# A change to a kernel

A Trainium2 kernel in Tile for eight cores. Each change is traced through the code before it is run; then its result is given, and at the end why.

## The inputs

From the reference program:

~~~python
D_MODEL = 1024
BATCH = 1
SEQ = 512
DEPTH = 1
CHUNK = 64
D_MIX = D_MODEL
HEAD_DIM = 64
ATT_HEADS = (D_MIX // 2) // HEAD_DIM
ATT_KV_HEADS = 2
ATT_GROUP = ATT_HEADS // ATT_KV_HEADS
D_ATT = ATT_HEADS * HEAD_DIM
D_KV = ATT_KV_HEADS * HEAD_DIM
WINDOW = 128
WINDOW_CHUNKS = WINDOW // CHUNK
ROPE_THETA = 10000.0
D_LRU = D_MIX - D_ATT
LRU_BLOCKS = 8
LRU_BLOCK_DIM = D_LRU // LRU_BLOCKS
CONV_WIDTH = 4
LRU_C = 8.0
D_IN_PROJ = D_ATT + 2 * D_KV + 2 * D_LRU
MEM_TOKENS = 256
MEM_HEADS = 4
MEM_HEAD_DIM = D_MODEL // MEM_HEADS
N_GROUPS = 4
EXPERTS_PER_GROUP = 4
N_EXPERTS = N_GROUPS * EXPERTS_PER_GROUP
TOP_K = 2
D_EXPERT = D_MODEL // 2
DEEPNORM_ALPHA = (2.0 * DEPTH) ** 0.25
DEEPNORM_BETA = (8.0 * DEPTH) ** -0.25
LN_EPS = 1e-5
NEG_INF = -1e30
kernel_name = "hybrid_swa_sink_rglru_hmoe_deepnorm"
~~~

The reference program's inputs, by name, type and shape, before any split over the cores:

~~~text
x: bfloat16 [1, 512, 1024]
mem: bfloat16 [1, 256, 1024]
ln_in_g: bfloat16 [1024]
ln_in_b: bfloat16 [1024]
w_in: bfloat16 [1, 1024, 1792]
attn_sink: bfloat16 [1, 8]
conv_w: bfloat16 [1, 4, 512]
conv_b: bfloat16 [1, 512]
w_rgate: bfloat16 [1, 8, 64, 64]
b_rgate: bfloat16 [1, 512]
w_igate: bfloat16 [1, 8, 64, 64]
b_igate: bfloat16 [1, 512]
lru_lambda: bfloat16 [1, 512]
norm_attn_g: bfloat16 [1, 512]
norm_lru_g: bfloat16 [1, 512]
w_out: bfloat16 [1, 1024, 1024]
ln1_g: bfloat16 [1, 1024]
ln1_b: bfloat16 [1, 1024]
wq_mem: bfloat16 [1, 1024, 1024]
wk_mem: bfloat16 [1, 1024, 1024]
wv_mem: bfloat16 [1, 1024, 1024]
wo_mem: bfloat16 [1, 1024, 1024]
ln2_g: bfloat16 [1, 1024]
ln2_b: bfloat16 [1, 1024]
w_router_group: bfloat16 [1, 1024, 4]
b_router_group: bfloat16 [1, 4]
w_router_expert: bfloat16 [1, 4, 1024, 4]
b_router_expert: bfloat16 [1, 4, 4]
w_gate_e: bfloat16 [1, 16, 1024, 512]
w_up_e: bfloat16 [1, 16, 1024, 512]
w_down_e: bfloat16 [1, 16, 512, 1024]
ln3_g: bfloat16 [1, 1024]
ln3_b: bfloat16 [1, 1024]
~~~

## The kernel

This version passes the check below. Parts that the changes do not touch are left out, as marked.

~~~python
import numpy as np
from concourse import mybir
import concourse.bass as bass
F32 = mybir.dt.float32
BF = mybir.dt.bfloat16
I32 = mybir.dt.int32
FH = mybir.dt.float16
AF = mybir.ActivationFunctionType
ALU = mybir.AluOpType
AX = mybir.AxisListType
ALPHA = 2.0 ** 0.25
EPS = 1e-5
C8 = ("core_a", "core_b", "hbm")
RG = [list(range(8))]
def input_shard_spec():
    return {
        "conv_w": (None, None, C8),
        "conv_b": (None, C8),
        "w_rgate": (None, C8, None, None),
        "b_rgate": (None, C8),
        "w_igate": (None, C8, None, None),
        "b_igate": (None, C8),
# ... lines 23 to 44 left out
def kernel(tc, ins, outs):
    nc = tc.nc
    V, S, G, T, SP = nc.vector, nc.scalar, nc.gpsimd, nc.tensor, nc.sync
# ... lines 48 to 51 left out
    def tt(eng, o, a, b, op):
        eng.tensor_tensor(out=o, in0=a, in1=b, op=op)
    with tc.sbuf_pool(name="sb", bufs=1) as sb:
        cur = [sb]
        def til(shape, dt, name):
            return cur[0].tile(shape, dt, name=name)
        def ptil(shape, dt, name):
            return sb.tile(shape, dt, name=name)
        stage1 = tc.sbuf_pool(name="sb1", bufs=1)
        pid = SP.partition_id()
        cur[0] = stage1.__enter__()
# ... lines 63 to 69 left out
        S.dma_start(out=csta[:], in_=csta_d[:, :])
        S.dma_start(out=veca[0:8, :], in_=ins["ln_in_g"].rearrange("(k p) -> k p", p=128))
        S.dma_start(out=veca[8:16, :], in_=ins["ln_in_b"].rearrange("(k p) -> k p", p=128))
# ... lines 73 to 89 left out
        G.dma_start(out=vecl[0:4, :].rearrange("a (h n) -> a h n", h=2), in_=ins["conv_w"][0].unsqueeze(1).broadcast_to([4, 2, 64]))
        for i, n in enumerate(["conv_b", "b_rgate", "b_igate", "lru_lambda"]):
            G.dma_start(out=vecl[4 + i:5 + i, :].rearrange("a (h n) -> a h n", h=2), in_=ins[n][:, :].unsqueeze(1).broadcast_to([1, 2, 64]))
        G.dma_start(out=sinkb[:], in_=ins["attn_sink"][:, :].broadcast_to([128, 1]))
        def vec_loads(names):
            for n in names:
                if n == "ng":
                    G.dma_start(out=vecs[32:40, 0:64], in_=ins["norm_attn_g"][0].rearrange("(k p) -> k p", p=64))
                    G.dma_start(out=vecs[32:40, 64:128], in_=ins["norm_lru_g"][0].rearrange("(k p) -> k p", p=64))
                else:
                    i = ["ln1_g", "ln1_b", "ln2_g", "ln2_b", "ln3_g", "ln3_b"].index(n)
                    G.dma_start(out=vecs[8 * i:8 * i + 8, :], in_=ins[n][0].rearrange("(k p) -> k p", p=128))
# ... lines 102 to 104 left out
        wge = ptil([128, 2, 8, 512], BF, "wge")
        wue = ptil([128, 2, 8, 512], BF, "wue")
# ... lines 107 to 116 left out
        wout = ptil([128, 8, 1024], BF, "wout")
# ... lines 118 to 130 left out
        V.tensor_copy(out=idb[:], in_=idf)
# ... lines 132 to 142 left out
        zerob = ptil([128, 128], BF, "zerob")
# ... lines 144 to 168 left out
        ms = til([128, 4, 2], F32, "ms")
# ... lines 170 to 188 left out
        with tc.psum_pool(name="ps1", bufs=1) as ps:
            def pst(shape, dt, name, tag=None, bufs=1):
                return ps.tile(shape, dt, name=name, tag=tag or name, bufs=bufs)
            ET = mybir.EngineType
            with tc.manual_schedule(engines={ET.PE, ET.Activation, ET.DVE, ET.Pool}):
                def xtr(j):
                    tp = pst([128, 8, 128], BF, "tp", tag="tp", bufs=2)
                    for k in range(8):
                        T.transpose(tp[:, k, :], xs[:, j, 128 * k:128 * k + 128], idb[:])
                    for h in range(2):
                        S.copy(xT[:, 4 * h:4 * h + 4, 128 * j:128 * j + 128], tp[:, 4 * h:4 * h + 4, :])
                bst = til([128, 4, 2, 6], F32, "bst")
                def stats(j):
                    for h in range(2):
                        V.bn_stats(out=bst[:, j, h, :], in_=xs[:, j, 512 * h:512 * h + 512])
                    V.bn_aggr(out=ms[:, j, :], in_=bst[:, j, :, :].rearrange("p a b -> p (a b)"))
                def wh(k, a, b):
                    if k % 2:
                        S.activation(whi[:, k, a:b], w[:, k, a:b], AF.Copy, scale=vT[:, k:k + 1])
                    else:
                        V.tensor_scalar(out=whi[:, k, a:b], in0=w[:, k, a:b], scalar1=vT[:, k:k + 1], scalar2=None, op0=ALU.mult)
                def wl(k, a, b):
                    V.scalar_tensor_tensor(out=wlo[:, k, a:b], in0=w[:, k, a:b], scalar=vT[:, k:k + 1], in1=whi[:, k, a:b], op0=ALU.mult, op1=ALU.subtract)
                wps = pst([128, 512], F32, "wps", tag="qp2")
                def warm(n):
                    for i in range(n):
                        T.matmul(wps[:], onesb[:], zw[:], start=True, stop=True)
# ... lines 216 to 258 left out
                def bcast512(i, name):
                    o = pst([128, 512], F32, name, tag="tp", bufs=2)
                    for j in range(4):
                        T.matmul(o[:, 128 * j:128 * j + 128], ms9[:, j, i, 0:1].broadcast_to([128, 128]), idb[:], start=True, stop=False)
                        T.matmul(o[:, 128 * j:128 * j + 128], ms9[:, j, i, 2:3].broadcast_to([128, 128]), idb[:], start=False, stop=True)
                    return o
# ... lines 265 to 279 left out
                def qproj(j, tag):
                    o = pst([128, 192], F32, "qpj", tag=tag)
                    for k in range(8):
                        T.matmul(o[:], xT[:, k, 128 * j:128 * j + 128], whi[:, k, 0:192], start=(k == 0), stop=False)
                    for k in range(8):
                        T.matmul(o[:], xT[:, k, 128 * j:128 * j + 128], wlo[:, k, 0:192], start=False, stop=False)
                    T.matmul(o[:], msT[:, 128 * j:128 * j + 128], cb6[:, 0:192], start=False, stop=True)
                    S.activation(qkv[:, j, :], o[:], AF.Copy, scale=rstd[:, j:j + 1])
                qproj(0, "qp0")
                H = 256
# ... lines 290 to 313 left out
                PT = til([128, 4, 128], F32, "PT")
                def rope(hf):
# ... lines 316 to 327 left out
                    if hf:
                        G.tensor_copy(out=ve[64:128, 2:4, :], in_=qkv[64:128, 1:3, 128:192])
                    else:
                        G.tensor_copy(out=ve[64:128, 1, :], in_=qkv[64:128, 0, 128:192])
                def heads(hf):
                    cs = slice(256 * hf, 256 * hf + 256)
                    tr = [pst([64, 256], F32, "tr", tag=t_, bufs=b_) for t_, b_ in (("qp%d" % (1 + hf), 1), ("tp", 2))]
                    for i in (1, 0):
                        for j in range(2):
                            T.transpose(tr[i][:, 128 * j:128 * j + 128], qk[:, 2 * hf + j, i, :], idf)
                    V.tensor_copy(out=kT[:, cs], in_=tr[1][:])
                    S.copy(qT[:, cs], tr[0][:])
                sps = {}
                def score_mm(hf):
                    sp = pst([128, 2, 128], F32, "sp", tag="qp0" if hf else "gx")
                    sps[hf] = sp
                    if hf == 0:
                        V.memset(sp[0:64, 0, 64:128], -1e30)
                    for c in range(4 * hf, 4 * hf + 4):
                        j = c // 2 - 2 * hf
                        qc = qT[:, 64 * c:64 * c + 64]
                        if c % 2:
                            T.matmul(sp[64:128, j, :], qc, kT[:, 64 * c - 64:64 * c + 64], start=True, stop=True)
                        else:
                            T.matmul(sp[0:64, j, 0:64], qc, kT[:, 64 * c:64 * c + 64], start=True, stop=True)
                            if c:
                                T.matmul(sp[0:64, j, 64:128], qc, kT[:, 64 * c - 64:64 * c], start=True, stop=True)
                def score_max(hf):
                    nm = til([128, 2], F32, "nm%d" % hf)
                    V.reduce_max(out=nm[:], in_=sps[hf][:], axis=AX.X)
                    V.tensor_scalar(out=nm[:], in0=nm[:], scalar1=-0.125, scalar2=nsink[:, 0:1], op0=ALU.mult, op1=ALU.min)
                    return nm
                def score_exp(hf, nm):
                    sp = sps[hf]
                    pp = til([128, 2, 128], F32, "pp%d" % hf)
                    den = til([128, 2], F32, "den%d" % hf)
                    es = til([128, 2], F32, "es%d" % hf)
                    S.activation(es[:], nm[:], AF.Exp, bias=nsink[:, 1:2])
                    for j in range(2):
                        S.activation(pp[:, j, :], sp[:, j, :], AF.Exp, scale=0.125, bias=nm[:, j:j + 1], accum_out=den[:, j:j + 1])
                    return pp, den, es
                def probs(hf, st):
                    pp, den, es = st
                    tt(V, den[:], den[:], es[:], ALU.add)
                    V.reciprocal(out=den[:], in_=den[:])
                    for j in range(2):
                        V.tensor_scalar(out=pp[:, j, :], in0=pp[:, j, :], scalar1=den[:, j:j + 1], scalar2=None, op0=ALU.mult)
                def pv_t(hf, st):
                    pp = st[0]
                    ptp = pst([128, 2, 128], F32, "ptp", tag="qp%d" % (1 + hf))
                    for j in range(2):
                        T.transpose(ptp[:, j, :], pp[:, j, :], idf)
                    S.copy(PT[:, 2 * hf:2 * hf + 2, :], ptp[:])
                def pv(hf):
                    yp = pst([64, 256], F32, "yp", tag="qp0" if hf else "gx")
                    for c in range(4 * hf, 4 * hf + 4):
                        j = c // 2
                        vv = qkv[:, j, 128:192] if c % 2 else ve[:, j, :]
                        T.matmul(yp[:, 64 * c - 256 * hf:64 * c + 64 - 256 * hf], vv, PT[:, j, 64 * (c % 2):64 * (c % 2) + 64], start=True, stop=True)
                    S.copy(yT[0:64, 256 * hf:256 * hf + 256], yp[:])
                V.tensor_scalar(out=nsink[:, 0:1], in0=sinkb[:], scalar1=-1.0, scalar2=None, op0=ALU.mult)
                V.tensor_copy(out=nsink[:, 1:2], in_=sinkb[:])
# ... lines 390 to 393 left out
                ip = pst([128, H], F32, "ip", tag="small", bufs=2)
                for g, dst in enumerate((rp, ip)):
                    for x_, hl in ((xch, 0), (xcl, 1)):
                        for h in range(2):
                            q = slice(64 * h, 64 * h + 64)
                            T.matmul(dst[q, :], wri[q, g, :], x_[q, :], start=(hl == 0), stop=(hl == 1), skip_group_check=True)
                av = til([128, H], F32, "av")
                ti = til([128, H], F32, "ti")
# ... lines 402 to 415 left out
                nmp = bcast512(0, "nmp")
                S.copy(nmb[:], nmp[:])
                S.activation(spc[:, 6:7], om[:, 0:1], AF.Exp)
                score_mm(0)
# ... lines 420 to 432 left out
                def mtr(q):
                    tp = pst([128, 2, 256], BF, "tpm", tag=("tp" if q // 2 else "small"), bufs=2)
                    for kk in range(2):
                        for j in range(2):
                            T.transpose(tp[:, kk, 128 * j:128 * j + 128], mem[:, j, 128 * (2 * q + kk):128 * (2 * q + kk) + 128], idb[:])
                    mtps[q] = tp
                def mte(q):
                    if q == 3:
                        V.tensor_copy(out=memT[:, 2 * q:2 * q + 2, :], in_=mtps[q][:])
                    else:
                        S.copy(memT[:, 2 * q:2 * q + 2, :], mtps[q][:])
                hh = til([128, H], F32, "hh")
                hi = til([128, 1], F32, "hinit")
# ... lines 446 to 475 left out
                V.memset(wrs[:, :, 40:41], 1.0 / 1024)
                with tc.collective(replica_groups=RG, shared_outs=[yr[:]], sems=1) as cc:
                    inc0 = cc.remote_dma_broadcast_einops(yr[:], yT[:].rearrange("p (s f) -> p s f", s=8), remote_sem=cc.sems[0], rearrange="R p S f -> S p R f")
                    cc.wait_inc(cc.sems[0], inc0, acquire=[yr[:]])
                G.tensor_copy(out=wr[0:1, 0, :], in_=yr[0:1, 0, 0:20])
                SP.dma_start(out=wr[:, :, 0:4], in_=ins["w_router_group"][0].rearrange("(k p) n -> p k n", p=128))
                for g in range(4):
                    SP.dma_start(out=wr[:, :, 4 + 4 * g:8 + 4 * g], in_=ins["w_router_expert"][0, g].rearrange("(k p) n -> p k n", p=128))
                V.tensor_copy(out=idh[:], in_=idf)
                V.tensor_copy(out=utri[:].rearrange("p (a b) -> p a b", a=2), in_=cstb[0:64, 256:320].unsqueeze(1).broadcast_to([64, 2, 64]))
                V.tensor_copy(out=iot[:], in_=cstb[:, 320:384])
                V.tensor_scalar(out=ga1[:], in0=vT[:, 16:32], scalar1=ALPHA, scalar2=None, op0=ALU.mult)
        stage1.__exit__(None, None, None)
        stage2 = tc.sbuf_pool(name="sb2", bufs=1, reuse_waits="tile")
        cur[0] = stage2.__enter__()
        xdt = [cur[0].tile([128, 8, 8, 32], BF, name="xd%d" % j, tag="xd%d" % j) for j in range(3)]
        xgt = [til([128, 8, 8, 32], BF, "xg%d" % j) for j in range(3)]
        xdt.append(xdt[2])
        xgt.append(xgt[2])
        xd = [t[:] for t in xdt]
        xg = [t[:] for t in xgt]
        yst = [til([128, 2, 1024], BF, "ys%d" % j) for j in range(3)]
        ys = [yst[0][:], yst[1][:], yst[2][:], yst[2][:]]
        ybt2 = til([128, 2, 1024], BF, "ybt2")
        Sg = [til([128, 2, 64], BF, "Sg%d" % j) for j in range(4)]
        def b64(ap2):
            return ap2.unsqueeze(2).broadcast_to([128, ap2.shape[1], 64])
        def bm(ap2, n=8):
            return ap2.unsqueeze(1).broadcast_to([128, n, 64])
        id64 = csta[0:64, 0:64]
        HS = [slice(0, 4), slice(4, 8)]
        ALLM = {ET.PE, ET.Activation, ET.DVE, ET.Pool}
        with tc.psum_pool(name="ps2", bufs=1, reuse_waits="tile") as ps:
            def pst(shape, dt, name, tag=None, bufs=1):
                return ps.tile(shape, dt, name=name, tag=tag or name, bufs=bufs)
            def proj(banks, wt, parts, tail=None):
                st_ = [True, True]
                def mm(m, k, p):
                    h = m // 4
                    T.matmul(banks[h][:, m % 4, :], wt[:, k, 128 * m:128 * m + 128], p[:, k, :], start=st_[h], stop=False, skip_group_check=True)
                    st_[h] = False
                for p in parts:
                    for k in range(4):
                        for m in range(8):
                            mm(m, k, p)
                yield
                for h in range(2):
                    for m in range(4 * h, 4 * h + 4):
                        for p in parts:
                            for k in range(4, 8):
                                mm(m, k, p)
                    yield
            with tc.manual_schedule(engines=ALLM):
                sq = cur[0].tile([128, 8, 64], BF, name="sq", tag="tH1")
                yg = cur[0].tile([128, 8, 64], F32, name="yg", tag="tB")
                y32 = cur[0].tile([128, 8, 64], F32, name="y32", tag="tA")
                yh = cur[0].tile([128, 8, 64], BF, name="yh", tag="tF")
                yl = cur[0].tile([128, 8, 64], BF, name="yl", tag="tG1")
                rsp = pst([64, 2], F32, "rsp", tag="st")
                S.activation(sq[:, HS[0]], yr[:, HS[0]], AF.Square)
                tt(V, sq[:, HS[1]], yr[:, HS[1]], yr[:, HS[1]], ALU.mult)
                for k in range(8):
                    T.matmul(rsp[:], sq[:, k, :], rones[:], start=(k == 0), stop=(k == 7))
                S.copy(kv[:], kvp[:])
                rme = til([64, 2], F32, "rme")
                V.tensor_scalar(out=rme[:], in0=rsp[:], scalar1=EPS, scalar2=None, op0=ALU.add)
                tt(G, rme[:], rme[:], hf5[0:64, 4:6], ALU.pow)
                tt(V, yg[:], yr[:], b64(vT[:, 48:56]), ALU.mult)
                with tc.collective(replica_groups=RG, shared_outs=[kvall[:]], sems=1) as cc:
                    inc1 = cc.remote_dma_broadcast_einops(kvall[:], kv[:], remote_sem=cc.sems[0], repeat="R p f -> S p R f")
                    for t_ in (wge[0:1, 0, 0, 0:1], wge[0:1, 1, 0, 0:1], wue[0:1, 0, 0, 0:1], wue[0:1, 1, 0, 0:1], wde[0:1, 0, 0, 0:1], wde[0:1, 1, 0, 0:1]):
                        G.tensor_copy(out=t_, in_=kv[0:1, 0:1])
                    cc.wait_inc(cc.sems[0], inc1, acquire=[kvall[:]])
                for e in range(2):
                    SP.dma_start(out=wge[:, e], in_=ins["w_gate_e"][0, bass.ds(pid + 8 * e, 1)].rearrange("o (k p) n -> p (o k) n", p=128))
                    SP.dma_start(out=wue[:, e], in_=ins["w_up_e"][0, bass.ds(pid + 8 * e, 1)].rearrange("o (k p) n -> p (o k) n", p=128))
                    SP.dma_start(out=wde[:, e], in_=ins["w_down_e"][0, bass.ds(pid + 8 * e, 1)].rearrange("o (k p) n -> p (o k) n", p=128))
                wp0 = pst([128, 512], F32, "wp0", tag="U", bufs=2)
                def warm1(n):
                    for i in range(n):
                        T.matmul(wp0[:], onesb[:], wout[:, i % 8, 0:512], start=True, stop=True)
                warm1(3)
                rmb = pst([128, 64], F32, "rmb", tag="st")
                for h in range(2):
                    T.matmul(rmb[64 * h:64 * h + 64, :], rme[:, h:h + 1].broadcast_to([64, 64]), id64, start=True, stop=True)
                warm1(2)
                for h in range(2):
                    tt(V, y32[:, HS[h]], yg[:, HS[h]], bm(rmb[:], 4), ALU.mult)
                    S.copy(yh[:, HS[h]], y32[:, HS[h]])
                for h in range(2):
                    tt(V, yl[:, HS[h]], y32[:, HS[h]], yh[:, HS[h]], ALU.subtract)
                def wscale(dst, c):
                    tt(V, wtmp[:], wr[:], vT[:, c:c + 8].unsqueeze(2).broadcast_to([128, 8, 20]), ALU.mult)
                    V.tensor_copy(out=dst[:, :, 0:20], in_=wtmp[:])
                    tt(V, dst[:, :, 20:40], wtmp[:], dst[:, :, 0:20], ALU.subtract)
                z1 = cur[0].tile([128, 8, 64], F32, name="z1", tag="tC")
                z1g = cur[0].tile([128, 8, 66], FH, name="z1g")
# ... lines 573 to 577 left out
                V.tensor_copy(out=z1g[:, :, 64:66], in_=vT[:, 16:32].rearrange("p (t k) -> p k t", t=2))
                it = proj(mp, wout, (yh, yl))
                next(it)
                for h in range(2):
                    next(it)
                    tt(V, z1[:, HS[h]], mp[h][:], x0a[:, HS[h]], ALU.add)
                    tt(V, z1g[:, HS[h], 0:64], z1[:, HS[h]], b64(vT[:, 16:24])[:, HS[h]], ALU.mult)
                    S.copy(z1h[:, HS[h]], z1[:, HS[h]])
                    if h:
                        tt(V, sqz[:, HS[h]], z1[:, HS[h]], z1[:, HS[h]], ALU.mult)
                    else:
                        S.activation(sqz[:, HS[h]], z1[:, HS[h]], AF.Square)
                list(it)
                def tstats(dst, z, sqt):
                    for k in range(8):
                        T.matmul(dst[:, 0:1], z[:, k, :], onesq[:], start=(k == 0), stop=False, skip_group_check=True)
                        T.matmul(dst[:, 1:2], sqt[:, k, :], onesb[:, 0:1], start=False, stop=False, skip_group_check=True)
                def tsmall(r4, stp):
                    n = r4.shape[0]
                    V.tensor_scalar(out=r4[:, 0:1], in0=stp[:, 0:1], scalar1=-1.0, scalar2=None, op0=ALU.mult)
                    V.scalar_tensor_tensor(out=r4[:, 3:4], in0=stp[:, 0:1], scalar=1.0, in1=r4[:, 0:1], op0=ALU.mult, op1=ALU.mult)
                    V.scalar_tensor_tensor(out=r4[:, 3:4], in0=stp[:, 1:2], scalar=EPS, in1=r4[:, 3:4], op0=ALU.add, op1=ALU.add)
                    tt(G, r4[:, 2:3], r4[:, 3:4], hf5[0:n, 4:5], ALU.pow)
                q2p = [pst([128, 4, 66], F32, "q2p", tag="U", bufs=2) for _ in range(2)]
                it = proj(q2p, wq, (z1g,))
                next(it)
                stp = pst([64, 2], F32, "stp", tag="st")
                tstats(stp, z1h, sqz)
                s4 = til([64, 4], F32, "s4")
# ... lines 607 to 611 left out
                def csums(h):
                    if h:
                        V.tensor_copy(out=cqs[:, HS[h]], in_=q2p[h][:, :, 64:66])
                    else:
                        S.copy(cqs[:, HS[h]], q2p[h][:, :, 64:66])
                    o = pst([2, 512], FH, "cbp", tag="mp", bufs=2)
                    cbp.append(o)
                    for m in range(4):
                        T.transpose(o[:, 128 * m:128 * m + 128], cqs[:, 4 * h + m, :], idh[:])
# ... lines 621 to 623 left out
                csums(0)
                S.copy(cbq[:, 0:512], cbp[0][:])
                csums(1)
                wscale(wrb, 40)
                S.copy(cbq[:, 512:768], cbp[1][:, 0:256])
                V.tensor_copy(out=cbq[:, 768:1024], in_=cbp[1][:, 256:512])
                rowp = pst([2, 64], F32, "rowp", tag="p2t")
                bcp = pst([128, 2, 64], F32, "bcp", tag="G", bufs=2)
                T.matmul(rowp[:], s4[:, 0:2], id64, start=True, stop=True)
                for i in range(2):
                    T.matmul(bcp[:, i, :], s4[:, 2 * i:2 * i + 1].broadcast_to([64, 128]), id64, start=True, stop=True)
                r2 = til([2, 64], FH, "r2")
                S.copy(r2[:], rowp[:])
                bcs = til([128, 2, 64], F32, "bcs")
                S.copy(bcs[:], bcp[:])
                q2 = til([128, 8, 64], FH, "q2")
                for h in range(2):
                    for m in range(4):
                        T.matmul(q2p[h][:, m, 0:64], cbq[:, 128 * (4 * h + m):128 * (4 * h + m) + 128], r2[:], start=False, stop=True, skip_group_check=True)
                    tt(V, q2[:, HS[h]], q2p[h][:, :, 0:64], bm(bcs[:, 1, :], 4), ALU.mult)
                x1 = cur[0].tile([128, 8, 64], F32, name="x1", tag="tE")
# ... lines 645 to 650 left out
                p2 = cur[0].tile([128, 2, 256], F32, name="p2", tag="tD")
# ... lines 652 to 655 left out
                for hp in range(2):
                    sp = pst([128, 256], F32, "s2p", tag="mp", bufs=2)
                    s2p.append(sp)
                    for h in range(2):
                        hd = 2 * hp + h
# ... lines 661 to 664 left out
                    S.activation(p2[:, hp, :], sp[:], AF.Exp, scale=0.0625, bias=nx[:, hp:hp + 1], accum_out=d2[:, hp:hp + 1])
                csp = pst([128, 2, 20], F32, "csp", tag="st")
                for i, src in enumerate((wrs, wrb)):
                    for k in range(8):
                        for hl in range(2):
                            T.matmul(csp[:, i, :], onesh[:], src[:, k, 20 * hl:20 * hl + 20], start=(k == 0 and hl == 0), stop=(k == 7 and hl == 1))
                o2p = []
                for hp in range(2):
                    V.reciprocal(out=d2[:, hp:hp + 1], in_=d2[:, hp:hp + 1])
                    V.tensor_scalar(out=p2h[:, hp, :], in0=p2[:, hp, :], scalar1=d2[:, hp:hp + 1], scalar2=None, op0=ALU.mult)
                    p2t = pst([128, 2, 128], FH, "p2t", tag="G", bufs=2)
                    for mt in range(2):
                        T.transpose(p2t[:, mt, :], p2h[:, hp, 128 * mt:128 * mt + 128], idh[:])
                    if hp:
                        S.copy(PT2[:, hp], p2t[:])
                    else:
                        V.tensor_copy(out=PT2[:, hp], in_=p2t[:])
                for hp in range(2):
                    op_ = pst([128, 4, 64], F32, "o2p", tag="U", bufs=2)
# ... lines 684 to 687 left out
                    if hp:
                        V.tensor_copy(out=o2h[:, HS[hp]], in_=op_[:])
                    else:
                        S.copy(o2h[:, HS[hp]], op_[:])
                V.tensor_copy(out=csr[:], in_=csp[:])
                tt(V, csr[:, 1, :], csr[:, 1, :], rbias[:], ALU.add)
# ... lines 694 to 696 left out
                z2 = cur[0].tile([128, 8, 64], F32, name="z2", tag="tA")
                z2h = cur[0].tile([128, 8, 64], FH, name="z2h", tag="tF")
                z2l = cur[0].tile([128, 8, 64], FH, name="z2l", tag="tG1")
                sqz2 = cur[0].tile([128, 8, 64], BF, name="sqz2", tag="tH1")
                for h in range(2):
                    next(it)
                    tt(V, z2[:, HS[h]], ymp[h][:], x1[:, HS[h]], ALU.add)
                    S.copy(z2h[:, HS[h]], z2[:, HS[h]])
                    S.activation(sqz2[:, HS[h]], z2[:, HS[h]], AF.Square)
                    tt(V, z2l[:, HS[h]], z2[:, HS[h]], z2h[:, HS[h]], ALU.subtract)
                list(it)
                lp = pst([128, 42], F32, "lp", tag="st")
                z2t = pst([128, 512], F32, "z2t", tag="p2t")
                for h in range(2):
                    for p in range(2):
                        o = lp[64 * p:64 * p + 64]
                        for k in range(4 * h, 4 * h + 4):
                            T.matmul(o[:, 0:41], z2h[:, k, :], wrs[:, k, :], start=(k == 0), stop=False, skip_group_check=True)
                            T.matmul(o[:, 41:42], sqz2[:, k, :], onesb[:, 0:1], start=False, stop=False, skip_group_check=True)
                        for k in range(4 * h, 4 * h + 4):
                            T.matmul(o[:, 0:20], z2l[:, k, :], wrs[:, k, 0:20], start=False, stop=(k == 7), skip_group_check=True)
                    for m in range(4 * h, 4 * h + 4):
                        T.transpose(z2t[64 * h:64 * h + 64, 128 * (m % 4):128 * (m % 4) + 128], z2[:, m, :], idf)
                r4 = til([128, 4], F32, "r4")
                tsmall(r4, lp[:, 40:42])
                z2g = cur[0].tile([128, 512], F32, name="z2g", tag="tB")
# ... lines 723 to 729 left out
                x2b = cur[0].tile([128, 512], BF, name="x2b", tag="tI1")
                x2f = cur[0].tile([128, 512], F32, name="x2f", tag="tC")
                c2t = cur[0].tile([128, 512], F32, name="c2t", tag="tB2")
# ... lines 733 to 748 left out
                def x2half(c):
                    V.scalar_tensor_tensor(out=x2b[:, c], in0=z2g[:, c], scalar=r4[:, 2:3], in1=c2t[:, c], op0=ALU.mult, op1=ALU.add)
                x2half(C1)
                def warm2(n):
                    wp = pst([128, 512], F32, "wp", tag="mp", bufs=2)
                    for i in range(n):
                        T.matmul(wp[:], onesb[:], wout[:, i % 8, 0:512], start=True, stop=True)
                cp = pst([128, 2, 16], F32, "cp", tag="st")
                T.matmul(cp[:, 0, :], utri[:], sel[0:64, :], start=True, stop=True)
                T.matmul(cp[:, 1, :], ones64[:], sel[0:64, :], start=True, stop=True)
                warm2(2)
                q1 = til([128, 16], F32, "q1")
                V.scalar_tensor_tensor(out=q1[:], in0=cp[:, 0, :], scalar=1.0, in1=sel[:], op0=ALU.add, op1=ALU.mult)
                csx = til([128, 8, 3], F32, "csx")
                mxo = til([128, 1], F32, "mxo")
                q1b = q1[:].rearrange("p (l s) -> p s l", s=8)
                ohs = [None] * 4
                def onehot(j):
                    P = til([128, 8, 2, 16], BF, "P%d" % j)
                    tt(V, P[:], q1b.unsqueeze(3).broadcast_to([128, 8, 2, 16]), iot[:, 16 * j:16 * j + 16].unsqueeze(1).unsqueeze(1).broadcast_to([128, 8, 2, 16]), ALU.is_equal)
                    ohs[j] = P
                def dispatch(j):
                    for mm in (1, 3, 0, 2):
                        dp = pst([128, 2, 256], F32, "dp", tag=("G" if mm // 2 else "U"), bufs=2)
                        h = mm // 2
                        for m2 in range(2):
                            m = 2 * mm + m2
                            T.matmul(dp[:, m2, :], x2b[64 * h:64 * h + 64, 128 * (m % 4):128 * (m % 4) + 128], ohs[j][64 * h:64 * h + 64].rearrange("p s l c -> p (s l c)"), start=True, stop=True)
                        o = xd[j][:, :, 2 * mm:2 * mm + 2, :].rearrange("p s m f -> p m s f")
                        i = dp[:].rearrange("p m (s f) -> p m s f", s=8)
                        if mm // 2:
                            S.copy(o, i)
                        else:
                            V.tensor_copy(out=o, in_=i)
                def ship(dst, src, pat):
                    with tc.collective(replica_groups=RG, shared_outs=[dst], sems=1) as cc:
                        (rs,) = cc.sems
                        inc = cc.remote_dma_broadcast_einops(dst, src, remote_sem=rs, rearrange=pat)
                        cc.wait_inc(rs, inc, acquire=[dst])
                def ffn_g(j, el):
                    Gp = pst([128, 4, 128], F32, "Gp", tag="G", bufs=2)
                    sg = cur[0].tile([128, 4, 128], BF, name="sg", tag="sg%d" % el)
                    for f in range(4):
                        for k in range(8):
                            T.matmul(Gp[:, f, :], wge[:, el, k, 128 * f:128 * f + 128], xg[j][:, :, k, 16 * el:16 * el + 16], start=(k == 0), stop=(k == 7))
                    S.activation(sg[:], Gp[:], AF.Silu)
                    return sg
                def ffn_u(j, el, sg):
                    hT = cur[0].tile([128, 4, 128], BF, name="hT", tag="hT%d" % el)
                    for i in range(2):
                        Up = pst([128, 2, 128], F32, "Up", tag="U", bufs=2)
                        for f in range(2):
                            for k in range(8):
                                T.matmul(Up[:, f, :], wue[:, el, k, 256 * i + 128 * f:256 * i + 128 * f + 128], xg[j][:, :, k, 16 * el:16 * el + 16], start=(k == 0), stop=(k == 7))
                        tt(V, hT[:, 2 * i:2 * i + 2], sg[:, 2 * i:2 * i + 2], Up[:], ALU.mult)
                    return hT
                def ffn_y(j, el, hT):
                    for h in range(2):
                        Yp = pst([128, 512], F32, "Yp", tag="mp", bufs=2)
                        for f in range(4):
                            T.matmul(Yp[:], hT[:, f, :], wde[:, el, f, 512 * h:512 * h + 512], start=(f == 0), stop=(f == 3))
                        if h:
                            S.copy(ys[j][:, el, 512 * h:512 * h + 512], Yp[:])
                        else:
                            V.tensor_copy(out=ys[j][:, el, 512 * h:512 * h + 512], in_=Yp[:])
                def ffn(j, el):
                    ffn_y(j, el, ffn_u(j, el, ffn_g(j, el)))
                FWD = "R p S f -> S p R f"
                BCK = "R (S c) f -> S (R c) f"
                def flat(t):
                    return t[:].rearrange("p r m f -> p r (m f)")
                onehot(0)
                x2half(C0)
                dispatch(0)
                V.tensor_copy(out=csx[:, :, 0:2], in_=cp[:, 1, :].rearrange("p (l s) -> p s l", s=8))
                V.reduce_max(out=mxo[:], in_=cp[:, 1, :], axis=AX.X)
                V.tensor_copy(out=csx[:, :, 2], in_=mxo[:].broadcast_to([128, 8]))
                onehot(1)
                warm2(3)
                dispatch(1)
                cr = til([128, 8, 3], F32, "cr")
                dsts = [flat(xgt[0]), cr[:], flat(xgt[1])]
                with tc.collective(replica_groups=RG, shared_outs=dsts, sems=3) as cc:
                    incs = []
                    for i, (dst, src, pat) in enumerate(zip(dsts, (flat(xdt[0]), csx[:], flat(xdt[1])), (FWD, "R p S f -> S p R f", FWD))):
                        incs.append(cc.remote_dma_broadcast_einops(dst, src, remote_sem=cc.sems[i], rearrange=pat))
                    for i in range(3):
                        cc.wait_inc(cc.sems[i], incs[i], acquire=[dsts[i]])
                warm2(2)
                z3p = [pst([128, 256], F32, "z3p%d" % u, tag=("p2t" if u else "st")) for u in range(2)]
                for u in range(2):
                    T.matmul(z3p[u][:], zerob[:], wout[:, 0, 0:256], start=True, stop=False, skip_group_check=True)
                nv = til([128, 2], F32, "nv")
                V.tensor_scalar(out=nv[:, 0:1], in0=t8[:, 0:1], scalar1=-1.0, scalar2=None, op0=ALU.mult)
                V.tensor_scalar(out=nv[:, 1:2], in0=gm[:, 0:1], scalar1=-1.0, scalar2=None, op0=ALU.mult)
                ge = til([128, 4], F32, "ge")
                ee = til([128, 16], F32, "ee")
                gs2 = til([128, 4], F32, "gs2")
                S.activation(ge[:], lg[:, 0:4], AF.Exp, bias=nv[:, 1:2], accum_out=gs2[:, 0:1])
                S.activation(ee[:], emf, AF.Exp, bias=nv[:, 0:1])
                S.activation(nv[:, 0:1], epst[:], AF.Silu)
                gates = til([128, 16], F32, "gates")
                tt(V, gates[:], ee[:], sel[:], ALU.mult)
                V.reduce_sum(out=gs2[:, 1:2], in_=gates[:], axis=AX.X)
                tt(V, gs2[:, 2:3], gs2[:, 0:1], gs2[:, 1:2], ALU.mult)
                V.reciprocal(out=gs2[:, 3:4], in_=gs2[:, 2:3])
                V.tensor_scalar(out=gates[:], in0=gates[:], scalar1=gs2[:, 3:4], scalar2=None, op0=ALU.mult)
                G.memset(ys[1], 0.0)
                G.tensor_scalar(out=x2f[:], in0=z2g[:], scalar1=r4[:, 2:3], scalar2=None, op0=ALU.mult)
                tt(G, x2f[:], x2f[:], c2t[:], ALU.add)
                def gate_slots(js):
                    gtp = pst([128, len(js), 2, 64], BF, "gtp", tag="mp", bufs=2)
                    for i, j in enumerate(js):
                        gpj = til([64, 2, 8, 16], BF, "gpj%d" % i)
                        tt(V, gpj[:], ohs[j][0:64].rearrange("p s l c -> p l s c"), gates[0:64, :].rearrange("p (l s) -> p l s", l=2).unsqueeze(3).broadcast_to([64, 2, 8, 16]), ALU.mult)
                        for el in range(2):
                            T.transpose(gtp[:, i, el, :], gpj[:, el].rearrange("p s c -> p (s c)"), idb[0:64, 0:64])
                    for i, j in enumerate(js):
                        V.tensor_copy(out=Sg[j][:], in_=gtp[:, i])
                sg0 = ffn_g(0, 0)
                gate_slots((0, 1))
                hT0 = ffn_u(0, 0, sg0)
                cm = til([1, 3], F32, "cm")
                ci = til([1, 3], I32, "ci")
                V.reduce_max(out=cm[:], in_=cr[0:1].rearrange("p r l -> p l r"), axis=AX.X)
                V.tensor_copy(out=ci[:], in_=cm[:])
                sg1 = ffn_g(0, 1)
                hT1 = ffn_u(0, 1, sg1)
                ffn_y(0, 0, hT0)
                ENG = (ET.PE, ET.Activation, ET.DVE)
                ne = [nc.values_load(ci[0:1, el:el + 1], engines=ENG, min_val=0, max_val=64) for el in range(2)]
                ovf = nc.values_load(ci[0:1, 2:3], engines=ENG + (ET.Pool, ET.SP), min_val=0, max_val=64)
                ffn_y(0, 1, hT1)
                for u in range(2):
                    S.activation(z3p[u][:], x2f[:, 256 * u:256 * u + 256], AF.Copy, scale=ALPHA)
                for el in range(2):
                    with tc.If(ne[el] > 16, preferred_fallthrough_block=True):
                        ffn(1, el)
                ybt = [cur[0].tile([128, 2, 1024], BF, name="yb%d" % j, tag="xd%d" % j) for j in range(2)]
                rows2 = lambda t: t.rearrange("p a b -> p (a b)")
                def combine(j, yb_, stop):
                    for u in range(2):
                        for el in range(2):
                            for h in range(2):
                                T.matmul(z3p[u][64 * h:64 * h + 64, :], Sg[j][:, el, :], yb_[:, el, 512 * h + 256 * u:512 * h + 256 * u + 256], start=False, stop=(stop and el == 1), skip_group_check=True)
                ship(rows2(ybt[0][:]), rows2(ys[0]), BCK)
                combine(0, ybt[0], False)
                ship(rows2(ybt[1][:]), rows2(ys[1]), BCK)
                z3g = cur[0].tile([128, 512], F32, name="z3g", tag="tE")
                b3 = til([128, 2, 6], F32, "b3")
                m3 = til([128, 2], F32, "m3")
                CC = (C0, C1)
                f4 = til([128, 4], F32, "f4")
                z3c = til([128, 512], F32, "z3c")
                ot = til([128, 512], BF, "ot")
                oall = [sb.tile([128, 8, 256], BF, name="oall%d" % i, tag=("wq", "wout")[i]) for i in range(2)]
                osrc = out[0].rearrange("(r t) (h f) -> h t r f", t=64, h=2)
                def finish_rows():
                    with tc.collective(replica_groups=RG, shared_outs=[o[:] for o in oall], sems=2) as cc:
                        for i, c in enumerate(CC):
                            V.bn_stats(out=b3[:, i, :], in_=z3p[i][:])
                        V.bn_aggr(out=m3[:], in_=b3[:].rearrange("p a b -> p (a b)"))
                        V.scalar_tensor_tensor(out=m3[:, 1:2], in0=m3[:, 0:1], scalar=m3[:, 0:1], in1=m3[:, 1:2], op0=ALU.mult, op1=ALU.add)
                        stp3 = pst([128, 2], F32, "stp3", tag="mp", bufs=2)
                        T.matmul(stp3[:], cstb[:, 384:512], m3[:], start=True, stop=True)
                        tt(V, z3g[:, C0], z3p[0][:], rows[:, 2, C0], ALU.mult)
                        tsmall(f4, stp3)
                        V.scalar_tensor_tensor(out=z3c[:, C0], in0=rows[:, 2, C0], scalar=f4[:, 0:1], in1=z3g[:, C0], op0=ALU.mult, op1=ALU.add)
                        tt(V, z3g[:, C1], z3p[1][:], rows[:, 2, C1], ALU.mult)
                        V.scalar_tensor_tensor(out=ot[:, C0], in0=z3c[:, C0], scalar=f4[:, 2:3], in1=rows[:, 3, C0], op0=ALU.mult, op1=ALU.add)
                        V.scalar_tensor_tensor(out=z3c[:, C1], in0=rows[:, 2, C1], scalar=f4[:, 0:1], in1=z3g[:, C1], op0=ALU.mult, op1=ALU.add)
                        V.scalar_tensor_tensor(out=ot[:, C1], in0=z3c[:, C1], scalar=f4[:, 2:3], in1=rows[:, 3, C1], op0=ALU.mult, op1=ALU.add)
                        incs = [cc.remote_dma_broadcast_einops(oall[i][:], ot[:, c], remote_sem=cc.sems[i], repeat="R p f -> S p R f") for i, c in enumerate(CC)]
                        for i, c in enumerate(CC):
                            cc.wait_inc(cc.sems[i], incs[i], acquire=[oall[i][:]])
                            SP.dma_start(out=osrc[0, :, :, c], in_=oall[i][0:64])
                            S.dma_start(out=osrc[1, :, :, c], in_=oall[i][64:128])
                combine(1, ybt[1], True)
                finish_rows()
                with tc.If(ovf > 32):
                    for j in (2, 3):
                        onehot(j)
                        gate_slots((j,))
                        dispatch(j)
                        ship(flat(xgt[j]), flat(xdt[j]), FWD)
                        for el in range(2):
                            ffn(j, el)
                        ship(rows2(ybt2[:]), rows2(ys[j]), BCK)
                        combine(j, ybt2, j == 3)
                    finish_rows()
        stage2.__exit__(None, None, None)
~~~

## The check

Each version is built for the chip and then run in the instruction-level simulator with its race detector on. The run must end, and the outputs must be finite and agree with the reference within bounds. A version can fail by a data race, a semaphore race, a deadlock, NaN or inf, wrong values, a read of memory that it has not written, or a refusal by the build. The simulator fills memory that was never written with NaN and refuses most reads of bytes that still belong to an earlier tile. Tile gives a tile its slot at its first write; tiles of one tag take their slots in the order in which the code first writes them, while other ready work may be reordered; a deadlock over slots is found when the kernel is built.

## Change 1, to the kernel above

~~~diff
--- before.py
+++ after.py
@@ -488,12 +488,10 @@
         stage1.__exit__(None, None, None)
         stage2 = tc.sbuf_pool(name="sb2", bufs=1, reuse_waits="tile")
         cur[0] = stage2.__enter__()
-        xdt = [cur[0].tile([128, 8, 8, 32], BF, name="xd%d" % j, tag="xd%d" % j) for j in range(3)]
-        xgt = [til([128, 8, 8, 32], BF, "xg%d" % j) for j in range(3)]
+        xdt = [[til([128, 8, 8, 16], BF, "xd%d%d" % (j, el)) for el in range(2)] for j in range(3)]
+        xgt = [[til([128, 8, 8, 16], BF, "xg%d%d" % (j, el)) for el in range(2)] for j in range(3)]
         xdt.append(xdt[2])
         xgt.append(xgt[2])
-        xd = [t[:] for t in xdt]
-        xg = [t[:] for t in xgt]
         yst = [til([128, 2, 1024], BF, "ys%d" % j) for j in range(3)]
         ys = [yst[0][:], yst[1][:], yst[2][:], yst[2][:]]
         ybt2 = til([128, 2, 1024], BF, "ybt2")
@@ -768,18 +766,20 @@
                     tt(V, P[:], q1b.unsqueeze(3).broadcast_to([128, 8, 2, 16]), iot[:, 16 * j:16 * j + 16].unsqueeze(1).unsqueeze(1).broadcast_to([128, 8, 2, 16]), ALU.is_equal)
                     ohs[j] = P
                 def dispatch(j):
-                    for mm in (1, 3, 0, 2):
-                        dp = pst([128, 2, 256], F32, "dp", tag=("G" if mm // 2 else "U"), bufs=2)
-                        h = mm // 2
-                        for m2 in range(2):
-                            m = 2 * mm + m2
-                            T.matmul(dp[:, m2, :], x2b[64 * h:64 * h + 64, 128 * (m % 4):128 * (m % 4) + 128], ohs[j][64 * h:64 * h + 64].rearrange("p s l c -> p (s l c)"), start=True, stop=True)
-                        o = xd[j][:, :, 2 * mm:2 * mm + 2, :].rearrange("p s m f -> p m s f")
-                        i = dp[:].rearrange("p m (s f) -> p m s f", s=8)
-                        if mm // 2:
-                            S.copy(o, i)
-                        else:
-                            V.tensor_copy(out=o, in_=i)
+                    for el in range(2):
+                        for cc_ in (1, 0):
+                            dp = pst([128, 4, 128], F32, "dp", tag=("G" if cc_ else "U"), bufs=2)
+                            for i in range(4):
+                                h, m = i // 2, 2 * cc_ + i % 2
+                                T.matmul(dp[:, i, :], x2b[64 * h:64 * h + 64, 128 * m:128 * m + 128], ohs[j][64 * h:64 * h + 64, :, el, :], start=True, stop=True)
+                            o = xdt[j][el][:, :, 4 * cc_:4 * cc_ + 4, :].rearrange("p s m f -> p m s f")
+                            i = dp[:].rearrange("p m (s f) -> p m s f", s=8)
+                            if cc_:
+                                S.copy(o, i)
+                            else:
+                                V.tensor_copy(out=o, in_=i)
+                def slot(k):
+                    return 4 * ((k % 4) // 2) + 2 * (k // 4) + k % 2
                 def ship(dst, src, pat):
                     with tc.collective(replica_groups=RG, shared_outs=[dst], sems=1) as cc:
                         (rs,) = cc.sems
@@ -790,7 +790,7 @@
                     sg = cur[0].tile([128, 4, 128], BF, name="sg", tag="sg%d" % el)
                     for f in range(4):
                         for k in range(8):
-                            T.matmul(Gp[:, f, :], wge[:, el, k, 128 * f:128 * f + 128], xg[j][:, :, k, 16 * el:16 * el + 16], start=(k == 0), stop=(k == 7))
+                            T.matmul(Gp[:, f, :], wge[:, el, k, 128 * f:128 * f + 128], xgt[j][el][:, :, slot(k), :], start=(k == 0), stop=(k == 7))
                     S.activation(sg[:], Gp[:], AF.Silu)
                     return sg
                 def ffn_u(j, el, sg):
@@ -799,7 +799,7 @@
                         Up = pst([128, 2, 128], F32, "Up", tag="U", bufs=2)
                         for f in range(2):
                             for k in range(8):
-                                T.matmul(Up[:, f, :], wue[:, el, k, 256 * i + 128 * f:256 * i + 128 * f + 128], xg[j][:, :, k, 16 * el:16 * el + 16], start=(k == 0), stop=(k == 7))
+                                T.matmul(Up[:, f, :], wue[:, el, k, 256 * i + 128 * f:256 * i + 128 * f + 128], xgt[j][el][:, :, slot(k), :], start=(k == 0), stop=(k == 7))
                         tt(V, hT[:, 2 * i:2 * i + 2], sg[:, 2 * i:2 * i + 2], Up[:], ALU.mult)
                     return hT
                 def ffn_y(j, el, hT):
@@ -827,12 +827,11 @@
                 warm2(3)
                 dispatch(1)
                 cr = til([128, 8, 3], F32, "cr")
-                dsts = [flat(xgt[0]), cr[:], flat(xgt[1])]
-                with tc.collective(replica_groups=RG, shared_outs=dsts, sems=3) as cc:
-                    incs = []
-                    for i, (dst, src, pat) in enumerate(zip(dsts, (flat(xdt[0]), csx[:], flat(xdt[1])), (FWD, "R p S f -> S p R f", FWD))):
-                        incs.append(cc.remote_dma_broadcast_einops(dst, src, remote_sem=cc.sems[i], rearrange=pat))
-                    for i in range(3):
+                dsts = [flat(xgt[0][0]), flat(xgt[0][1]), cr[:], flat(xgt[1][0]), flat(xgt[1][1])]
+                srcs = [flat(xdt[0][0]), flat(xdt[0][1]), csx[:], flat(xdt[1][0]), flat(xdt[1][1])]
+                with tc.collective(replica_groups=RG, shared_outs=dsts, sems=5) as cc:
+                    incs = [cc.remote_dma_broadcast_einops(dst, src, remote_sem=cc.sems[i], rearrange=FWD) for i, (dst, src) in enumerate(zip(dsts, srcs))]
+                    for i in range(5):
                         cc.wait_inc(cc.sems[i], incs[i], acquire=[dsts[i]])
                 warm2(2)
                 z3p = [pst([128, 256], F32, "z3p%d" % u, tag=("p2t" if u else "st")) for u in range(2)]
@@ -884,7 +883,7 @@
                 for el in range(2):
                     with tc.If(ne[el] > 16, preferred_fallthrough_block=True):
                         ffn(1, el)
-                ybt = [cur[0].tile([128, 2, 1024], BF, name="yb%d" % j, tag="xd%d" % j) for j in range(2)]
+                ybt = [til([128, 2, 1024], BF, "yb%d" % j) for j in range(2)]
                 rows2 = lambda t: t.rearrange("p a b -> p (a b)")
                 def combine(j, yb_, stop):
                     for u in range(2):
@@ -899,7 +898,7 @@
                 m3 = til([128, 2], F32, "m3")
                 CC = (C0, C1)
                 f4 = til([128, 4], F32, "f4")
-                z3c = til([128, 512], F32, "z3c")
+                z3c = cur[0].tile([128, 512], F32, name="z3c", tag="tC")
                 ot = til([128, 512], BF, "ot")
                 oall = [sb.tile([128, 8, 256], BF, name="oall%d" % i, tag=("wq", "wout")[i]) for i in range(2)]
                 osrc = out[0].rearrange("(r t) (h f) -> h t r f", t=64, h=2)
@@ -930,7 +929,8 @@
                         onehot(j)
                         gate_slots((j,))
                         dispatch(j)
-                        ship(flat(xgt[j]), flat(xdt[j]), FWD)
+                        for el in range(2):
+                            ship(flat(xgt[j][el]), flat(xdt[j][el]), FWD)
                         for el in range(2):
                             ffn(j, el)
                         ship(rows2(ybt2[:]), rows2(ys[j]), BCK)
~~~

### Trace

1. The diff, hunk by hunk.
   - Hunk 1: `xdt` and `xgt` become pairs per `el`, each `[128, 8, 8, 16]` BF under its own tag (`xd00` and so on). The views `xd` and `xg` go.
   - Hunk 2: `dispatch` loops over `el` and `cc_`. `dp` becomes `[128, 4, 128]` F32 on tags `G`/`U`. A new `slot(k)` appears.
   - Hunks 3 and 4: `ffn_g` and `ffn_u` read `xgt[j][el][:, :, slot(k), :]`.
   - Hunk 5: the collective carries five transfers and `sems=5`.
   - Hunk 6: `ybt` leaves the tags `xd0`/`xd1` for new ones, `yb0`/`yb1`.
   - Hunk 7: `z3c` moves to tag `tC`.
   - Hunk 8: the overflow path ships two halves.

2. Hunk 1, names and bytes. An old `xd` tile is 8·8·32·2 = 4096 B per partition; two new ones are 2·8·8·16·2 = 4096 B. The same holds for `xgt`. `xdt.append(xdt[2])` now appends the pair, so index 3 still means the third set. `flat` takes `t[:]` of a tile, and every new call passes `xdt[j][el]` or `xgt[j][el]`, which are tiles. Every printed use of `xd[...]` or `xg[...]` is replaced by the diff.

3. Hunk 2, indices. In the old code chunk m (0 to 7) lies in `x2b` at partitions 64·(m//4) and columns 128·(m%4), which matches the `z2t` transposes. In the new code:
   - `cc_`=1, i=0: h=0, m=2, chunk 2, slot 4.
   - `cc_`=1, i=1: chunk 3, slot 5.
   - `cc_`=1, i=2: h=1, m=2, chunk 6, slot 6.
   - `cc_`=0, i=3: h=1, m=1, chunk 5, slot 3.
   
   `slot(2)` = 4·1+0+0 = 4, `slot(6)` = 4+2+0 = 6, `slot(5)` = 0+2+1 = 3, `slot(7)` = 4+2+1 = 7. The permutation agrees for writer and reader, and it is the same on all cores, so the FFN pairs each weight chunk k with the right activations.

4. Hunk 2, the one-hot operand. `P` is `[128, 8, 2, 16]`, and `ohs[j][64 * h:64 * h + 64, :, el, :]` is 64 partitions by 8 by 16, 128 columns, strided in the free dimension. The output `dp[:, i, :]` has 128 columns. The column order is s, c; the copy reads `(s f)` with s=8, f=16 and writes `[p, m, s, f]` into a matching view of 4 by 8 by 16. Both lhsT and rhs start at partition 64h, so the row position is consistent. The shapes are legal.

5. Hunk 2, PSUM. `dp` is 4·128·4 = 2048 B, exactly one bank. Per dispatch two `U` and two `G` tiles are taken, as in the old loop, so slot rotation is unchanged. All four matmuls use `start=True, stop=True`, so a later clear of the written bits costs no partial sum.

6. Hunk 2, which part of the array writes the bank. In the old loop `h = mm // 2` is fixed for a whole `dp`: both matmuls into the bank contract over the same 64 partitions, and the tag (`U` for h=0, `G` for h=1) keeps the two halves in separate banks. The new inner line is `h, m = i // 2, 2 * cc_ + i % 2`. With `cc_`=1, el=0:
   - i=0 and i=1 read `x2b[0:64, ...]` and `ohs[0][0:64, ...]`: K=64 at row position 0.
   - i=2 and i=3 read `x2b[64:128, ...]` and `ohs[0][64:128, ...]`: K=64 at row position 64.
   
   All four outputs cover 128 partitions, so all four quadrants, of one bank. Are the writes of i=1 and i=2 ordered? They touch disjoint columns (128:256 and 256:384), but the Trainium skill's PSUM page says collisions go by bank and quadrant, not address. It also says different row tiles may not access one bank at once and that software must synchronise them; such a pair was measured to raise the collision error at four or more fp32 columns per matmul.

7. Does anything stand between i=1 and i=2? They are successive `T.matmul` calls with no other engine's work between them. Both depend only on `x2b` (both halves written before `dispatch(0)`) and on `ohs[0]`, so i=2 waits for nothing that i=1 produces. The tensor engine page of the Trainium skill says matmuls in distinct row groups run concurrently, starting about 4 ns apart. It also says they complete in program order, but completion order does not keep 128-column streams from overlapping. Tile's bank tracker leaves two tensor-engine instructions to queue order, and row tiles sharing one bank are the stated exception to that being enough. So the pair i=1, i=2 is an unordered conflict, and it recurs for both `cc_`, both `el` and both `dispatch` calls.

8. Does the same pattern exist unharmed in the printed old code? In the gate matmuls, `dst[q, :]` with `wri[q, g, :]` uses two row halves, but each writes its own partitions `q`, hence different quadrants. In `combine`, `Sg[j][:, el, :]` contracts over 128 partitions. In `cp`, both matmuls read `sel[0:64, :]`, one row tile. In `rmb`, `rme` and `id64` both start at partition 0. `q2p` mixes K=128 with a K=2 matmul, but those share rows and are not disjoint row tiles. No printed place has disjoint row halves in one bank and quadrant, so the conflict is new.

9. Hunks 3 and 4. `xgt[j][el][:, :, slot(k), :]` is 128 partitions by 8 by 16, the same N=128 as before. Its bytes come from the transfers of hunk 5 for j=0,1 and of hunk 8 for j=2,3. Reads under `If(ne[el] > 16)` for j=1 follow the waits of the collective, since `acquire` lists every destination.

10. Hunk 5. `srcs` and `dsts` both hold five entries in the same order. Transfer i increments `cc.sems[i]`, and the wait on `cc.sems[i]` uses `incs[i]`, one semaphore per transfer. The old `csx` pattern string equals `FWD`. No two transfers share a count, so no wait can be met by another's increment.

11. Hunk 6. `ybt` used to reuse the `xd` slots; now it costs 2·4096 = 8192 B more, while `z3c` frees 2048 B: +6144 B net. The full SBUF sum cannot be formed from the printed lines. Dropping the alias also drops waits on the old `xd` reads, but those bytes are now separate.

12. Hunk 7. Tag `tC` holds `z1`, then `x2f`, then `z3c`, each 2048 B. The printed last read of `x2f` is `S.activation(z3p[u][:], x2f[...], AF.Copy, scale=ALPHA)`, before any write of `z3c` in `finish_rows`. The first write of `z3c` waits for that release, and nothing that `x2f` needs comes after it, so no cycle forms.

13. Hunk 8. The two `ship` calls per j run before both `ffn` calls. The path is taken only for `ovf > 32`, and its `dispatch` repeats the pattern of step 6.

14. Weighing. Layout, transfers, semaphores and the `tC` reuse close. Space cannot be fully formed, and +6144 B leaves a small chance of a refusal by the build. The fault met on every schedule is in `dispatch(0)`: matmuls on row halves 0:64 and 64:128 back to back into one bank and the same quadrants. The forecast is a PSUM bank conflict reported as a data race.

Verdict before the run: it fails with a data race (chance of passing: 14 in 100).

### Result

The version failed with a data race.

~~~text
concourse.bass_interp.WorkerRaceCondition: Worker process crashed during simulation: 1 (exit code 1), 2 (exit code 1), 3 (exit code 1), 4 (exit code 1), 5 (exit code 1), 6 (exit code 1), 7 (exit code 1), 8 (exit code 1)
Worker 1 raised bass_rust.PsumBankConflict: PSUM bank conflict (core 0): PE WRITE(dp_1336) and the earlier PE WRITE(dp_1336) both use PSUM bank 7, partitions 0-31, and nothing orders them: the earlier instruction is PE instruction #1286 and engine PE is only synchronized with PE instructions through #1278. PSUM collision: two Tensor Engine matmuls from different row tiles (stationary operands at SBUF partitions 0 and 64, tiling mode 64x128) write the same PSUM bank quadrant (partitions 0-127 and 0-127) without ordering. The PE array runs different row tiles of one tiling mode concurrently; on  [cut]
Prior Instruction I-1338 :  PE Matmult out=[dt.float32@dp_1336_set+128:[[512, 128], [1, 128]]] in=[dt.bfloat16@P0_1333_set:[[256, 64], [32, 8], [1, 16]], dt.bfloat16@x2b_1305_set+384:[[512, 64], [1, 128]]] start_tensor_calc=True stop_tensor_calc=True tile_size=(64, 128) tile_position=(0, 0) ldweights=False  layer=timed_kernel
Current Instruction I-1339 :  PE Matmult out=[dt.float32@dp_1336_set+256:[[512, 128], [1, 128]]] in=[dt.bfloat16@P0_1333_set+16384:[[256, 64], [32, 8], [1, 16]], dt.bfloat16@x2b_1305_set+33024:[[512, 64], [1, 128]]] start_tensor_calc=True stop_tensor_calc=True tile_size=(64, 128) tile_position=(64, 0) ldweights=False  layer=timed_kernel
Prior Instruction Traceback:
File "kernel.py", line 822, in kernel
dispatch(0)
File "kernel.py", line 774, in dispatch
T.matmul(dp[:, i, :], x2b[64 * h:64 * h + 64, 128 * m:128 * m + 128], ohs[j][64 * h:64 * h + 64, :, el, :], start=True, stop=True)
~~~

## Trying a fix

Step 6 found this fault: the columns at +128 (stationary operand at SBUF partition 0) and +256 (partition 64) of `dp_1336` are its i=1 and i=2. Each `dp` must come from one row half, so `cc_` has to choose the half, with `slot` following.

~~~diff
--- before.py
+++ after.py
@@ -771,5 +771,5 @@
                             dp = pst([128, 4, 128], F32, "dp", tag=("G" if cc_ else "U"), bufs=2)
                             for i in range(4):
-                                h, m = i // 2, 2 * cc_ + i % 2
+                                h, m = cc_, i
                                 T.matmul(dp[:, i, :], x2b[64 * h:64 * h + 64, 128 * m:128 * m + 128], ohs[j][64 * h:64 * h + 64, :, el, :], start=True, stop=True)
                             o = xdt[j][el][:, :, 4 * cc_:4 * cc_ + 4, :].rearrange("p s m f -> p m s f")
@@ -780,5 +780,5 @@
                                 V.tensor_copy(out=o, in_=i)
                 def slot(k):
-                    return 4 * ((k % 4) // 2) + 2 * (k // 4) + k % 2
+                    return k
                 def ship(dst, src, pat):
                     with tc.collective(replica_groups=RG, shared_outs=[dst], sems=1) as cc:
~~~

Every `G` bank now takes only row half 64:128 and every `U` bank only 0:64, in all `dispatch` calls. Slot 4·h+i holds chunk 4·h+i, so `slot(k)` must be k, and it is. Tile shapes, tags and space do not change, and the build already accepted them. What remains is a later fault that this one hid, in the five transfers, the moved `ybt` or `z3c`, or the overflow path's two `ship` calls. Chance of passing: 86 in 100.

The patched version was refused by the build.

~~~text
(Matmult: I-1288)Source Kernel "test_kernel:timed_kernel"File "kernel.py",line 717 [INTERNAL_ERROR] [NCC_IBIR151] PSUM partition on transpose matrix multiplication outputs must be 0, got partition 64 instead! - Please open a support ticket at https:/issues/new. You may also be able to obtain more information using the 'XLA_IR_DEBUG' and 'XLA_HLO_DEBUG' environment variables.
~~~

### A second try, on top of the first

The run does not report the first fault again, so the row-half patch is neither confirmed nor faulted: another refusal shows. The message names line 717 and partition 64. Counting back from line 774 of the first traceback, 717 is the `T.transpose` into `z2t[64 * h:64 * h + 64, ...]`; h=1 starts the output at partition 64, where the build wants 0. Neither the change nor the patch touches that line. Why the kernel before the change got past it, the message does not tell. A repair must fill partitions 64 to 127 without a transpose instruction. An ordinary matmul of `z2[:, m, :]` with the identity `idf` gives the same 64 by 128 block, and `lp` already writes partitions 64 to 127 from 128 rows. Every other printed `T.transpose` starts its output at partition 0.

~~~diff
--- before.py
+++ after.py
@@ -715,5 +715,5 @@
                             T.matmul(o[:, 0:20], z2l[:, k, :], wrs[:, k, 0:20], start=False, stop=(k == 7), skip_group_check=True)
                     for m in range(4 * h, 4 * h + 4):
-                        T.transpose(z2t[64 * h:64 * h + 64, 128 * (m % 4):128 * (m % 4) + 128], z2[:, m, :], idf)
+                        T.matmul(z2t[64 * h:64 * h + 64, 128 * (m % 4):128 * (m % 4) + 128], z2[:, m, :], idf, start=True, stop=True)
                 r4 = til([128, 4], F32, "r4")
                 tsmall(r4, lp[:, 40:42])
~~~

With no transpose left whose output starts at partition 64, the refusal has no printed line to rest on. Each matmul overwrites its own 128 columns and nothing accumulates in `z2t`, so repeated `start=True` loses no sum; all eight use 128 rows. Risks are an unprinted line of the same kind, a rule on float32 matmuls there, and a fault in the transfers, `ybt` or the overflow path. That the plain kernel passed with this line lowers the odds. Chance of passing: 72 in 100.

The patched version passed the check.

The pass bears out the two patches together. The first, run alone, was refused by the build; the second was never run alone, and the patched version was not run on a chip. The row-half conflict is cured and the refused transpose is gone; no run shows why the unchanged kernel was not refused. That "the build already accepted them" holds for tile shapes, tags and space: the first run had its tiles placed and reached the simulator; but it held the same `z2t` line that the next run's build refused. The first try's list of what remained did not include that line. In the second try, "A repair must fill partitions 64 to 127 without a transpose instruction" is too strong: the message only asks that the output start at partition 0. Given up is the grouping of `dispatch` by column halves.

## Why change 1 failed

The deciding rule comes from the Trainium skill's PSUM page and the message: different row tiles of one tiling mode may not write the same quadrant of one bank at the same time, and software must order them. Before the change each `dp` had one h, with `U` for h=0 and `G` for h=1, and that kept the halves apart.

The build's refusal has a rule of its own: by its message, the output of this float32 transpose into `z2t` had to start at PSUM partition 0, though the kernel before the change passed with the same line. An ordinary matmul with the identity may start at partition 64, as the pass shows.

A run of the failing version on a chip would be at risk too: the page records error 1004 for such pairs at four or more fp32 columns, and these have 128. This kernel was not run on one.

The trace in hindsight. Step 6 decided the case: it asked whether i=1 and i=2 are ordered, and named the disjoint columns and the shared quadrants. Step 7 closed it by separating completion order from overlap. Both hold.

Step 11 left the SBUF total open (8192 − 2048 = +6144 B). The patched version keeps those tiles and passes, so the space is there and no slot deadlock arises. The failing run stopped in `dispatch(0)`, so it did not itself settle the values and waits of steps 3, 9 and 10. The pass bears out the transfers and their waits, with the chunk order of step 3 replaced by slot k for chunk k. It does not show that the overflow path of step 13 was taken. Step 12 rested partly on left-out lines, as other uses of `tC` are not all printed.

The trace did not foresee the refusal of the `z2t` transpose, a line which the change leaves alone.

To carry over. When matmul loops are regrouped so that operands from partitions 0:64 and 64:128 alternate, check that the row halves write different PSUM banks or different quadrants of one bank, or that something orders the halves. Disjoint columns in one bank and quadrant are not enough.
